# A change to a kernel

A Trainium2 kernel in raw Bass. Each change is traced through the code before it is run; then its result is given, and at the end why.

## The inputs

From the reference program:

~~~python
D_MODEL = 2048
BATCH = 1
SEQ = 256
DEPTH = 2
PLE_DIM = 256
POOL_EXPAND = 2
E_POOL = POOL_EXPAND * D_MODEL
POOL_WINDOWS = (2, 4, 8, 16)
N_POOL_GROUPS = len(POOL_WINDOWS)
G_POOL = E_POOL // N_POOL_GROUPS
N_HEADS = D_MODEL // 128
Q_RANK = 512
KV_RANK = 512
NOPE_DIM = 128
ROPE_DIM = 64
V_DIM = 128
QK_DIM = NOPE_DIM + ROPE_DIM
E_MLA = N_HEADS * V_DIM
ROPE_THETA = 10000.0
Q_BLOCK = 128
SM_SCALE = QK_DIM ** -0.5
NEG_INF = -1e30
EPS = 1e-6
N_POOL_LAYERS = (DEPTH + 1) // 2
N_MLA_LAYERS = DEPTH // 2
MLA_IN_DIM = Q_RANK + KV_RANK + ROPE_DIM + E_MLA
DEPTH_2 = 1
MEM_LEN = 256
HEAD_DIM = 64
A_WIDTH = 3 * D_MODEL // 8
A_HEADS = A_WIDTH // HEAD_DIM
A_PATTERNS = ((128, 1), (512, 4), (2048, 16))
B_WIDTH = D_MODEL // 4
B_HEADS = B_WIDTH // HEAD_DIM
BLOCK_Q = 128
C_HEADS = 4
C_VW = 3 * D_MODEL // 8
C_DV = C_VW // C_HEADS
C_DK = C_DV // 2
C_KW = C_HEADS * C_DK
C_GATE_RANK = 16
C_GATE_TAU = 16.0
C_CHUNK = 64
MIX_WIDTH = A_WIDTH + B_WIDTH + C_VW
def setup_inputs(seed=0):
    out = dict(first_inputs(seed))
    for name, value in second_inputs(seed + 1).items():
        if name != "x":
            out[name + "_2"] = value
    return out
def setup_inputs(seed=0):
    import zlib
    import numpy as np
    out = dict(_drawn_inputs(seed))
    spreads = {}
    factors = {'pool_scale': 2.949,
     'mla_q_norm': 4.87,
     'mla_kv_norm': 3.716,
     'ple_norm': 8.0,
     'mem_norm_2': 8.0,
     'f_bias_2': 64.0,
     'c_gate_b_2': 7.554,
     'c_norm_2': 5.779,
     'norm_cross_2': 8.0,
     'conv_b_2': 38.233,
     'norm_ffn_2': 8.0}
    for name, (base, spread) in spreads.items():
        noise = np.random.default_rng([zlib.crc32(name.encode()), seed]).standard_normal(out[name].shape)
        drawn = base * np.exp(spread * noise) if base else spread * noise
        out[name] = __import__('jax').numpy.asarray(drawn.astype(out[name].dtype))
    for name, factor in factors.items():
        out[name] = (out[name] * factor).astype(out[name].dtype)
    return out
~~~

## The kernel

This version passes the check below. Parts that the changes do not touch are left out, as marked.

~~~python
import math
from contextlib import ExitStack, contextmanager
import numpy as np
import concourse.bass as bass
from concourse import mybir
F32, F32R, I32 = mybir.dt.float32, mybir.dt.float32r, mybir.dt.int32
ACT = mybir.ActivationFunctionType
ALU = mybir.AluOpType
AXX = mybir.AxisListType.X
D = 2048
T = 256
KT = D // 128
NCH = D // 512
# ... lines 14 to 19 left out
A_W, B_W, C_KW, C_VW = 768, 512, 384, 768
A_H, B_H, C_H, C_DK, C_DV = 12, 8, 4, 96, 192
Z_W = 3 * A_W + 3 * B_W + B_H + 2 * C_KW + 2 * C_VW + 16
Z_QA, Z_KA, Z_VA = 0, A_W, 2 * A_W
Z_QB, Z_KB, Z_VB = 3 * A_W, 3 * A_W + B_W, 3 * A_W + 2 * B_W
Z_FL = 3 * A_W + 3 * B_W
# ... lines 26 to 32 left out
BUCKETS, MAX_DIST = 32, 2048
MASKED = -1e30
RAW, RING, LEAD = 8, 4, 3
LINEARS = [("pool", 160, 24), ("pool_out", 64, 4), ("proj0", 4, 4), ("gate0", 32, 4), ("mla_in", 49, 7), ("uq", 12, 6),
# ... lines 37 to 39 left out
CHUNKS_END = {n: sum(c for _, _, c in LINEARS[:k + 1]) for k, (n, _, _) in enumerate(LINEARS)}
TOTAL_UNITS = UNITS_END["down"]
GAIN_TILES = [
# ... lines 43 to 47 left out
GAIN = {name: 128 * t + sum(n for _, n in tile[:k]) for t, tile in enumerate(GAIN_TILES) for k, (name, _) in enumerate(tile)}
def shape_constants():
# ... lines 50 to 76 left out
    masks = [np.eye(128, dtype=bool)]
    for size in (128, 64, 32, 16, 8, 4, 2):
        mid = b // size * size + size // 2
        decay.append(((b >= mid) & (a >= mid) & (a <= b)) | ((b < mid) & (a > b) & (a < mid)))
        masks.append((a // size == b // size) & (b % size >= size // 2) & (a % size < size // 2))
    decay = np.stack(decay, 1).astype(np.float32).reshape(128, 9 * 128)
    masks = np.stack(masks, 1).astype(np.float32).reshape(128, 8 * 128)
# ... lines 84 to 90 stand in the diff
    def at(self, name, k=0):
        v = self.n.get(name, 0) + k
        return self.reg * self.per[name] + v if self.reg is not None and self.per.get(name) else v
    def add(self, name, k=1):
        self.n[name] = self.n.get(name, 0) + k
    @contextmanager
    def loop(self, reg, turns, **per):
        begin = dict(self.n)
        self.reg, self.per = reg, per
        yield
        got = {k: v - begin.get(k, 0) for k, v in self.n.items() if v != begin.get(k, 0)}
        assert got == {k: v for k, v in per.items() if v}, f"loop counts {got}, said {per}"
        for k, v in got.items():
            self.n[k] = begin.get(k, 0) + turns * v
        self.reg, self.per = None, {}
def units_of(nkt, width=512):
# ... lines 107 to 110 left out
def build(nc, a, out):
# ... lines 112 to 114 left out
    def S(name):
        if name not in sems:
            sems[name] = ctx.enter_context(nc.semaphore(name))
        return sems[name]
    base = (nc.sbuf_base + 63) // 64 * 64
    limit = nc.sbuf_usable_end
    def at(name, off, shape, dt=F32):
        size = int(np.prod(shape[1:])) * 4
        assert base + off + size <= limit, (name, base + off + size - limit)
        return nc.alloc_sbuf_tensor_at(name, shape, dt, offset=base + off)[:]
# ... lines 125 to 129 left out
    raw = fixed("raw", [128, RAW, 1024])
    w_hi = fixed("w_hi", [128, RING, 1024], F32R)
    w_lo = fixed("w_lo", [128, RING, 1024], F32R)
# ... lines 133 to 136 left out
    junk = fixed("junk", [128, 512])
# ... lines 138 to 140 left out
    rstd = fixed("rstd", [128, 16, 2])
# ... lines 142 to 144 left out
    def arena(name, off, shape, dt=F32):
        return at(name, A0 + off, shape, dt)
    xh = arena("x_hi", 0, [128, KT, T], F32R)
    xl = arena("x_lo", 16384, [128, KT, T], F32R)
# ... lines 149 to 190 left out
    LG_ = [arena(f"logits{j}", 7680 * j + 5632, [128, 512]) for j in range(4)]
    assert 7680 * 4 <= 32768
    nmx = arena("neg_max", 30720, [128, 4, 2])
    psm = arena("prob_sum", 30752, [128, 4, 2])
    prc = arena("prob_scale", 30784, [128, 4, 2])
# ... lines 196 to 232 stand in the diff
    fgs = arena("ffn_gate", 109568, [128, 2, 512])
    fvs = arena("ffn_val", 113664, [128, 2, 512])
    fcv = arena("ffn_conv", 117760, [128, 4, T])
    fyl = arena("ffn_y_lo", 32768, [128, FKT, T], F32R)
# ... lines 237 to 239 left out
    ps = ctx.enter_context(nc.psum_tensor("ps", [128, 8, 512], F32))[:]
    def MM(s, tt):
        return ps[:, 2 * s + tt, :]
    def TB(b):
        return ps[:, 4 + b, :]
# ... lines 245 to 255 left out
    w_in2, w_out2 = weights(a["w_in_2"][0]), weights(a["w_out_2"][0])
# ... lines 257 to 260 left out
    WB = len(WINDOWS)
    def products(eng, linear, more=0):
        eng.wait_ge(S("w_used"), UNITS_END[linear] + RING + more)
    def evacuated(eng, linear):
# ... lines 265 to 270 stand in the diff
    def banks_read(eng, t):
        for b in range(4):
            eng.wait_ge(S(f"t_free{b}"), (t.n["bank"] - b + 3) // 4 + 1)
    def gated(eng, n, chunks=4):
        eng.wait_ge(S("gated"), 2 + 4 * n + chunks)
    AT = {"mla": 0, "a": 16, "b": 28, "cross": 36, "end": 40}
    def heads_done(eng, before):
        eng.wait_ge(S("at_done"), AT[before] + 4)
# ... lines 279 to 283 left out
    def load_gains(eng, tiles, sem):
        for n in tiles:
            at_row = 0
            for name, r in GAIN_TILES[n]:
                eng.dma_start(rows[at_row:at_row + r, n, :], vectors[name].rearrange("(r c) -> r c", c=128)).then_inc(S(sem), 16)
                at_row += r
    def over_heads(eng, t, heads, step, behind=0, **per_turn):
# ... lines 291 to 304 left out
    def _(sp):
        t = Tally()
        def unit(src, kts, width):
# ... lines 308 to 312 left out
            dst = raw[:, slot, 0:n].rearrange("p (k n) -> p k n", n=width)
            sp.dma_start(dst, src).then_inc(S(f"raw_full{slot}"), 16)
            t.add("unit")
        def chunk(w, nkt, col, width=512):
            for kts in units_of(nkt, width):
                unit(w[:, kts[0]:kts[-1] + 1, bass.ds(col, width)], kts, width)
        def load(dst, src, sem):
            sp.dma_start(dst, src).then_inc(S(sem), 16)
        for tt in range(2):
            load(h[:, tt, :], a["x"][0, tt * 128:(tt + 1) * 128, :], "h_in")
        load(band.rearrange("p w n -> p (w n)"), a["c_band"], "band_in")
        with sp.Fori(0, WB) as g, t.loop(g, WB, unit=UNITS_POOL):
# ... lines 325 to 331 left out
        with sp.Fori(0, 2) as g, t.loop(g, 2, unit=32):
            for c in range(2):
                chunk(w_pout, 32, g * 1024 + c * 512)
        def columns(w, col=0):
            with sp.Fori(0, 2) as g, t.loop(g, 2, unit=16):
                for c in range(2):
                    chunk(w, KT, g * 1024 + (c * 512 + col))
# ... lines 339 to 349 left out
        with sp.Fori(0, 2) as g, t.loop(g, 2, unit=8):
            for c in range(4):
                chunk(w_ukv, 4, g * 2048 + c * 512)
        columns(w_mout)
# ... lines 354 to 364 stand in the diff
        with sp.Fori(0, 10) as g, t.loop(g, 10, unit=16):
            chunk(w_up, KT, g * 512 + D_FF)
            chunk(w_up, KT, g * 512)
        chunk(w_up, KT, 5120 + D_FF, 384)
# ... lines 369 to 372 left out
        for c in range(2):
            sp.wait_ge(S("final"), c + 1)
            load(out[0, c * 128:(c + 1) * 128, :], fout[:, c, :], "out_done")
        sp.wait_ge(S("out_done"), 32)
    @block.tensor
    def _(pe):
        t = Tally()
        pe.sem_inc(S("w_used"), RING)
        def take_bank():
            b = t.n.get("bank", 0) % 4
            pe.wait_ge(S(f"t_free{b}"), t.at(f"bank{b}", 1))
            t.add("bank")
            t.add(f"bank{b}")
            return b
        def to_bank(src, f0, tiles=2):
# ... lines 388 to 393 left out
        def xpose(src, nkt, ready=None):
# ... lines 395 to 405 left out
        def chunk(xhi, xlo, nkt, width=512, ready=None):
# ... lines 407 to 409 left out
            for kts in units:
                slot = t.n.get("unit", 0) % RING
                pe.wait_ge(S("w_lo"), t.at("unit", RAW + 1))
                for n, k in enumerate(kts):
# ... lines 414 to 417 left out
                    for tt in range(2):
                        tok = slice(tt * 128, tt * 128 + 128)
                        dst = MM(s, tt)[:, 0:width]
# ... lines 421 to 428 left out
        def first_chunk(src, source_ready=None):
            first = t.n["bank"]
            def turn(g):
                if source_ready:
                    source_ready(g)
                to_bank(src, g * 256)
            def ready(k):
                if k % 2 == 0:
                    if k // 2 + 3 < KT // 2:
                        turn(k // 2 + 3)
                    n = first + k // 2
                    pe.wait_ge(S(f"t_free{n % 4}"), n // 4 + 2)
            for g in range(3):
                turn(g)
            chunk(xh, xl, KT, ready=ready)
        def linear(src, source_ready=None):
            first_chunk(src, source_ready)
            for _ in range(3):
                chunk(xh, xl, KT)
        def columns(xhi=xh, xlo=xl, nkt=KT, turns=2, ready=None):
            with pe.Fori(0, turns) as g, t.loop(g, turns, unit=2 * len(units_of(nkt)), chunk=2, set0=1, set1=1):
                for c in range(2):
                    chunk(xhi, xlo, nkt, ready=ready if c == 0 else None)
# ... lines 452 to 466 left out
        with pe.Fori(0, WB) as g, t.loop(g, WB, unit=UNITS_POOL, chunk=6, set0=3, set1=3, bank=8, bank0=2, bank1=2,
                                         bank2=2, bank3=2):
# ... lines 469 to 497 left out
        columns(yh, yl, 32, ready=lambda k: pe.wait_ge(S("y_lo"), k // 8 + 1) if k % 8 == 0 else None)
# ... lines 499 to 509 left out
        for tt in range(2):
# ... lines 511 to 518 left out
        with pe.Fori(0, 2) as g, t.loop(g, 2, unit=8, chunk=4, set0=2, set1=2):
            for c in range(4):
                chunk(klh, kll, 4, ready=ready_kv if c == 0 else None)
        def attention(heads, d, dv, v_src, keys0=128, pe_part=False, forget=False):
            def step(j, head):
# ... lines 524 to 552 left out
                if head(1) is not None:
                    s = slot(j, 1)
                    pe.wait_ge(S("at_TE"), t.at("at", j))
                    for q, (c0, nk) in enumerate(((0, keys0), (keys0, 256))):
                        dst, tok = ps[:, s, c0:c0 + nk], slice(q * 128, q * 128 + 128)
# ... lines 558 to 571 left out
        ready_ple = last_banks(1)
        linear(gm)
        layer_end(1, ready_ple)
# ... lines 575 to 606 stand in the diff
            for m, c0 in enumerate((Z_QC, Z_KC)):
                for tt in range(2):
                    last = pe.transpose(TB(b)[0:C_DK, m * 256 + tt * 128:m * 256 + tt * 128 + 128],
                                        z[:, tt, c0 + hd * C_DK:c0 + hd * C_DK + C_DK], ident)
            last.then_inc(S("t_full"), 1)
        def decay_sums(lv):
            s = lv % 2
            if lv >= 2:
                pe.wait_ge(S("gla_e"), lv - 1)
# ... lines 616 to 620 left out
        pe.wait_ge(S("gla_in"), 48)
        decay_sums(0)
        banks_read(pe, t)
        for tt in range(2):
# ... lines 625 to 628 left out
            last.then_inc(S("t_full"), 1)
        for lv in range(8):
            if lv < 7:
                decay_sums(lv + 1)
            pe.wait_ge(S("gla_s"), lv + 1)
            for tt in range(2 if lv else 1):
                b = take_bank()
# ... lines 636 to 642 stand in the diff
        for hd in range(C_H):
            v0, v1 = (z[:, tt, Z_VC + hd * C_DV:Z_VC + (hd + 1) * C_DV] for tt in range(2))
            pe.matmul(ps[:, hd, 0:C_DV], gat[:, 0, hd, :], v0, start=True, stop=True)
# ... lines 646 to 653 stand in the diff
        xpose(cot, 4)
        ready = last_banks(2)
        for c in range(NCH):
            chunk(xh, xl, 4, ready=ready if c == 0 else None)
        first_chunk(h, lambda g: chunk_out(pe, "co", g // 2))
        def to_features(src, width, s, v):
            pe.wait_ge(S(f"mm_free{s}"), v)
# ... lines 661 to 671 left out
        with pe.Fori(0, 9) as g, t.loop(g, 9, unit=16, chunk=2, set0=1, set1=1, bank=4, bank0=1, bank1=1, bank2=1, bank3=1):
# ... lines 673 to 682 left out
    def _(act):
        t = Tally()
        def hi(k):
            for _ in range(k):
                u = t.n.get("unit", 0)
                if t.reg is not None or u < TOTAL_UNITS:
                    slot = u % RAW
                    full = 16 * (u // RAW + 1)
                    act.wait_ge(S(f"raw_full{slot}"), t.reg * (t.per["unit"] * 16 // RAW) + full if t.reg is not None else full)
                    act.wait_ge(S("w_used"), t.at("unit", 1))
                    act.activation(w_hi[:, u % RING, :], raw[:, slot, :], ACT.Copy).then_inc(S("w_hi"), 1)
                t.add("unit")
        def chunk(units):
            hi(units)
            s = t.n.get("chunk", 0) % 2
            t.add("chunk")
            act.wait_ge(S("w_used"), t.at("unit", RING - LEAD))
            return s
        def skip(units):
            hi(units)
            t.add("chunk")
        def xpose_hi(dst, nkt, g0=None):
            for g in range(nkt // 2):
                act.wait_ge(S("t_full"), t.at("bank", 1))
# ... lines 707 to 709 left out
                else:
                    for k in range(2):
                        last = act.activation(dst[:, 2 * g + k, :], bank[:, k * 256:k * 256 + 256], ACT.Copy,
# ... lines 713 to 722 stand in the diff
                for c in range(NCH):
                    square(src[:, tt, c * 512:(c + 1) * 512], sums[:, slot, tt, c:c + 1])
            act.wait_ge(S("junk_written"), t.at("junk"))
            act.sem_inc(S(f"sums{slot}"), 1)
        def first_chunk(g0=None, src=None, slot=None):
            for g in range(KT // 2):
                xpose_hi(xh[:, 2 * g:2 * g + 2, :], 2, None if g0 is None else g0 + 2 * g)
                hi(1)
                if src is not None:
                    c, tt = g // 2, g % 2
                    square(src[:, tt, c * 512:(c + 1) * 512], sums[:, slot, tt, c:c + 1])
            if src is not None:
                act.wait_ge(S("junk_written"), t.at("junk"))
                act.sem_inc(S(f"sums{slot}"), 1)
                root(slot)
            s = t.n["chunk"] % 2
            t.add("chunk")
            act.wait_ge(S("w_used"), t.at("unit", RING - LEAD))
            if src is not None:
                act.wait_ge(S(f"rstd{slot}"), 1)
            return s
# ... lines 744 to 746 left out
        def read_out(s, dst, func=ACT.Copy, scale=None, width=512):
            for tt in range(2):
                last = act.activation(dst(tt), MM(s, tt)[:, 0:width], func, scale=1.0 if scale is None else rstd[:, scale, tt:tt + 1])
            last.then_inc(S(f"mm_free{s}"), 1)
# ... lines 751 to 772 left out
        with act.Fori(0, WB) as g, t.loop(g, WB, unit=UNITS_POOL, chunk=6, bank=8):
# ... lines 774 to 781 left out
            for c in range(2):
                for k2 in range(2):
                    b = t.n["bank"] % 4
                    act.wait_ge(S("t_full"), t.at("bank", 1))
                    for k in range(2):
                        f = c * 4 + 2 * k2 + k
                        last = act.activation(y32[:, bass.ds(g * 8 + f, 1), :].rearrange("p o n -> p (o n)"),
                                              TB(b)[:, k * 256:k * 256 + 256], ACT.Copy,
                                              scale=gain[:, bass.ds(g * 8 + (GAIN["pool_scale"] + f), 1)])
# ... lines 791 to 818 left out
        with act.Fori(0, 2) as g, t.loop(g, 2, unit=16, chunk=2):
# ... lines 820 to 833 left out
        with act.Fori(0, 2) as g, t.loop(g, 2, unit=8, chunk=4):
            for c in range(4):
                read_out(chunk(2), lambda tt: kv[:, tt, bass.ds(g * 2048 + c * 512, 512)], scale=5)
        def attention(heads, d, keys0=128, pe_part=False):
            def step(j, head):
# ... lines 839 to 843 left out
                if head(0) is not None:
# ... lines 845 to 848 left out
                    act.activation(QK[s][0:d], TB(s)[0:d, :].rearrange("p (m n) -> p m n", m=2), ACT.Copy).then_inc(S("at_TE"), 1)
                if head(2) is not None:
                    s = slot(j, 2)
                    act.wait_ge(S("at_L"), t.at("at", j - 1))
                    for q, (c0, n) in enumerate(((0, keys0), (keys0, 256))):
                        last = act.activation(LG_[s][:, c0:c0 + n], LG_[s][:, c0:c0 + n], ACT.Exp, bias=nmx[:, s, q:q + 1],
                                              accum_out=psm[:, s, q:q + 1])
# ... lines 856 to 859 left out
        xpose_hi(ph, 2)
        for c in range(NCH):
            mixer_chunk(chunk(8) if c else first_chunk(), 6, c)
# ... lines 863 to 911 stand in the diff
            act.wait_ge(S("t_full"), t.at("bank", 1))
            b = t.n["bank"] % 4
            act.activation(gq[:, hd, :], TB(b)[0:C_DK, 0:256], ACT.Copy, scale=C_DK ** -0.5)
            act.activation(gk[:, hd, :], TB(b)[0:C_DK, 256:512], ACT.Copy).then_inc(S(f"t_free{b}"), 1)
# ... lines 916 to 933 stand in the diff
        products(act, "out2")
        read_out(first_chunk(GAIN["cross"], h, 10), lambda tt: cqt[:, tt, :], scale=10)
        attention(4, 128, keys0=256)
# ... lines 937 to 942 left out
        def silu_conv(width):
            act.wait_ge(S("conv_done"), t.at("conv", 1))
            act.activation(fcv[:, 0:width // 128, :], fcv[:, 0:width // 128, :], ACT.Silu).then_inc(S("conv_silu"), 1)
# ... lines 946 to 952 left out
        with act.Fori(0, 9) as g, t.loop(g, 9, unit=16, chunk=2, conv=1, bank=4):
            up_turn(512, 512)
        up_turn(512, 384)
        for n in range(4):
            act.wait_ge(S("y_pairs"), 2 * n + 2)
            act.activation(fyh[:, 8 * n:8 * n + 8, :], fy[:, 8 * n:8 * n + 8, :], ACT.Copy).then_inc(S("fy_hi"), 1)
# ... lines 959 to 971 left out
    def _(dve):
        t = Tally()
        dve.sem_inc(S("w_lo"), RAW)
        for name in ("mm_free0", "mm_free1", "t_free0", "t_free1", "t_free2", "t_free3"):
            dve.sem_inc(S(name), 1)
        dve.sem_inc(S("gated"), 2)
        dve.sem_inc(S("at_done"), 4)
        dve.sem_inc(S("at_PTE"), 4)
        def link(ins):
            ins.then_inc(S("dve_chain"), 1)
            t.add("chain")
            dve.wait_ge(S("dve_chain"), t.at("chain"))
        def lo(k):
            for _ in range(k):
                u = t.n.get("unit", 0)
                if t.reg is not None or u < TOTAL_UNITS:
                    dve.wait_ge(S("w_hi"), t.at("unit", 1))
                    dve.tensor_tensor(w_lo[:, u % RING, :], raw[:, u % RAW, :], w_hi[:, u % RING, :].bitcast(F32), ALU.subtract)\
                       .then_inc(S("w_lo"), 1)
                t.add("unit")
        def chunk(units):
            lo(units)
            s = t.n.get("chunk", 0) % 2
            t.add("chunk")
            dve.wait_ge(S("w_used"), t.at("unit", RING - LEAD))
            return s
        def skip(units):
            lo(units)
            t.add("chunk")
        def xpose_lo(dst, hi_part, nkt, g0=None):
# ... lines 1002 to 1016 left out
        def first_chunk(g0=None, slot=None, between=None):
            for g in range(KT // 2):
                k = slice(2 * g, 2 * g + 2)
                xpose_lo(xl[:, k, :], xh[:, k, :], 2, None if g0 is None else g0 + 2 * g)
                lo(1)
                if between:
                    between(g)
            if slot is not None:
                norm(slot)
            s = t.n["chunk"] % 2
            t.add("chunk")
            return s
        def mean(slot, width, cols=NCH):
# ... lines 1030 to 1035 left out
        def norm(slot, width=D):
# ... lines 1037 to 1043 left out
        for tt in range(2):
# ... lines 1045 to 1061 left out
        with dve.Fori(0, WB) as g, t.loop(g, WB, unit=UNITS_POOL, chunk=6, bank=8, xh=4):
# ... lines 1063 to 1079 left out
        def columns(turns=2, units=8):
            with dve.Fori(0, turns) as g, t.loop(g, turns, unit=2 * units, chunk=2):
                for c in range(2):
                    skip(units)
# ... lines 1084 to 1119 left out
        columns(units=16)
# ... lines 1121 to 1138 left out
        last = rope(kpe[:, :, 0:32], kpe[:, :, 32:64], rc_cos, rc_sin, [x[:, :, 0, :] for x in (ra, rb, rc_, rd)])
# ... lines 1140 to 1145 left out
        with dve.Fori(0, 2) as g, t.loop(g, 2, unit=8, chunk=4):
# ... lines 1147 to 1150 left out
        for tt in range(2):
# ... lines 1152 to 1157 left out
        def attention(heads, dv, scale, mask, put, keys0=128):
            def step(j, head):
# ... lines 1160 to 1166 left out
                if head(1) is not None:
                    s = slot(j, 1)
                    dve.wait_ge(S("at_S"), t.at("at", j))
                    for q, (c0, nk) in enumerate(((0, keys0), (keys0, 256))):
                        src, dst = ps[:, s, c0:c0 + nk], LG_[s][:, c0:c0 + nk]
# ... lines 1172 to 1178 left out
                    last.then_inc(S("at_L"), 1)
# ... lines 1180 to 1187 left out
        xpose_lo(pl, ph, 2)
        first_chunk()
        for c in range(1, NCH):
            skip(8)
# ... lines 1192 to 1222 stand in the diff
        t.add("bank", C_H)
        dve.wait_ge(S("gla_in"), 48)
        def attn_part(tt, lv, first=False):
            dve.wait_ge(S("t_full"), t.at("bank", 1))
            b = t.n["bank"] % 4
            src = TB(b).rearrange("p (h n) -> p h n", h=C_H)
            if first:
                ins = dve.tensor_tensor(gat[:, tt], src, gmask[:, 0, :].unsqueeze(1).broadcast_to([128, C_H, 128]), ALU.mult)
            elif lv == 0:
                ins = dve.tensor_copy(gat[:, 2], src)
            else:
                ins = dve.copy_predicated(gat[:, tt], gmask[:, lv, :].bitcast(I32).unsqueeze(1).broadcast_to([128, C_H, 128]), src)
            ins.then_inc(S(f"t_free{b}"), 1)
            t.add("bank")
# ... lines 1237 to 1270 stand in the diff
            add_chunk(chunk(8), c * 512)
        first_chunk(GAIN["cross"], 10)
        attention(4, 128, 128 ** -0.5, None, into(cot, 128, 0), keys0=256)
        xpose_lo(xl, xh, 4)
# ... lines 1275 to 1277 left out
        def up_turn(width, tile, then, units=8):
# ... lines 1279 to 1282 left out
            last.then_inc(S(f"mm_free{s}"), 1)
# ... lines 1284 to 1287 left out
            dve.wait_ge(S("t_full"), t.at("bank", 2))
# ... lines 1289 to 1309 left out
            for k2 in range(2):
                n = min(2, nt - 2 * k2)
                b = t.n["bank"] % 4
                ins = dve.tensor_tensor(fy[:, bass.ds(tile + 2 * k2, n), :], fcv[:, 2 * k2:2 * k2 + n, :],
# ... lines 1314 to 1319 left out
        with dve.Fori(0, 9) as g, t.loop(g, 9, unit=16, chunk=2, chain=3, bank=4, conv=1, pair=1):
# ... lines 1321 to 1336 left out
        for tt in range(2):
# ... lines 1338 to 1340 left out
    def _(pool):
        t = Tally()
        def stage(heads, d, q_src, k_src, q_cols=None, rows_src=None):
            def step(j, head):
                s = slot(j, 0)
                if head(4) is None:
                    if j == 0:
                        pool.wait_ge(S("at_done"), t.at("at", 4))
                elif rows_src is not None:
                    pool.wait_ge(S("at_S"), t.at("at", j - 3))
                else:
                    pool.wait_ge(S("at_T"), t.at("at", j - 3))
                pool.tensor_copy(SQ[s][:, :, 0:q_cols or d], q_src(head(0)))
                if rows_src is not None:
                    pool.tensor_copy(QP[s][0:2, :], rows_src(head(0)))
                pool.tensor_copy(SK[s][:, :, 0:d], k_src(head(0))).then_inc(S("at_stage"), 1)
            over_heads(pool, t, heads, step)
        def load(dst, src, sem):
            pool.dma_start(dst, src).then_inc(S(sem), 16)
# ... lines 1360 to 1367 left out
        layer_end(0)
        pool.wait_ge(S("mla_ready"), 2)
        load(ptok, tokens(a["p"][1, 0]), "ple_in1")
# ... lines 1371 to 1401 stand in the diff
        load(fgain, a["norm_final_2"].unsqueeze(0).broadcast_to([128, D]), "final_gain_in")
    ctx.close()
_INS = ["x", "p", "positions", "pre_norm", "post_norm", "pool_w_in", "pool_w_group", "pool_scale", "pool_w_out", "mla_w_in",
# ... lines 1405 to 1421 left out
~~~

## The check

Each version is built for the chip and then run in the instruction-level simulator with its race detector on. The run must end, and the outputs must be finite and agree with the reference within bounds. A version can fail by a data race, a semaphore race, a deadlock, NaN or inf, wrong values, a read of memory that it has not written, or a refusal by the build. The simulator fills memory that was never written with NaN and refuses most reads of bytes that still belong to an earlier tile.

## Change 1, to the kernel above

~~~diff
--- before.py
+++ after.py
@@ -84,7 +84,8 @@
     trio = np.concatenate([(a <= b), np.ones((128, 128), bool)], 1).astype(np.float32)
     freq = (10000.0 ** (-np.arange(0, ROPE, 2, dtype=np.float32) / np.float32(ROPE))).astype(np.float32)
     return {"ident": ident, "flip": np.ascontiguousarray(ident[::-1]), "band": band.reshape(128, 4 * 384), "causal": causal, "rel": rel, "decay": decay,
-            "masks": masks, "trio": trio, "freq": freq[None, :]}
+            "masks": masks, "trio": trio, "freq": freq[None, :],
+            "ones": np.ones((1, B_H * T), np.float32)}
 class Tally:
     def __init__(self):
         self.n, self.reg, self.per = {}, None, {}
@@ -196,37 +197,38 @@
     KVM = 115456 - 512
     memt = arena("mem_tokens", 32768, [128, 2, D])
     kvm = arena("mem_kv", KVM, [128, 2, 1024])
-    z = arena("z", 32768, [128, 2, Z_W])
-    relb = arena("rel_bias", 82112, [128, A_H, T])
-    mix = arena("mixed", 94400, [128, 2, D])
+    relb = arena("rel_bias", 32768, [128, A_H, T])
+    Z0 = 32768 + A_H * T * 4
+    z = arena("z", Z0, [128, 2, Z_W])
+    MIX0 = Z0 + 2 * Z_W * 4
+    mix = arena("mixed", MIX0, [128, 2, D])
     lgd = arena("log_decay", 110784, [128, 2, 392])
-    reltab = arena("rel_table", 0, [33, A_H])
-    relone = arena("rel_onehot", 64, [33, 384])
-    relrow = arena("rel_rows", 1600, [A_H, 384])
-    lx = arena("gate_logits", 4096, [128, 2, 392])
-    la = arena("gate_abs", 8192, [128, 2, 392])
-    lm = arena("gate_min", 12288, [128, 2, 392])
-    glt = arena("gl_T", 16384, [17, T])
-    w2a = arena("gate_w2", 18432, [17, C_KW])
-    fbias = arena("f_bias", 20480, [128, B_H])
-    flip = arena("flip", 24576, [128, 128])
-    trio = arena("running_sum", 20736, [128, 256])
-    lf8 = arena("log_forget", 21760, [128, 2, B_H])
+    la = arena("gate_abs", MIX0, [128, 2, 392])
+    lm = arena("gate_min", MIX0 + 3136, [128, 2, 392])
+    glt = arena("gl_T", MIX0 + 6272, [17, T])
+    w2a = arena("gate_w2", MIX0 + 7296, [17, C_KW])
+    trio = arena("running_sum", MIX0 + 8832, [128, 256])
+    relone = arena("rel_onehot", MIX0 + 9856, [33, 384])
+    relrow = arena("rel_rows", MIX0 + 11392, [A_H, 384])
+    flip = arena("flip", MIX0 + 12928, [128, 128])
+    reltab = arena("rel_table", MIX0 + 13440, [33, A_H])
+    fbias = arena("f_bias", MIX0 + 13504, [128, B_H])
+    lf8 = arena("log_forget", MIX0 + 13536, [128, 2, B_H])
     crow, ncrow = junk[0:B_H, 0:256], junk[0:B_H, 256:512]
     ck2 = arena("forget_k", 32768, [2, B_H, T])
-    cq2 = arena("forget_q", 32768 + 4 * Z_W, [2, B_H, T])
+    cq2 = arena("forget_q", 40960, [2, B_H, T])
+    dmat = arena("gla_sums", Z0 + 4096, [128, 9, 128])
+    gmask = arena("gla_masks", Z0 + 4 * Z_W, [128, 8, 128])
+    cnb = arena("c_norm", Z0 + 4 * Z_W + 4096, [128, C_DV])
+    assert 4096 + 9 * 512 <= 3 * A_W * 4 and 4096 + C_DV * 4 <= 3 * A_W * 4
     gq = arena("gla_q_T", 0, [96, C_H, T])
     gk = arena("gla_k_T", 4096, [96, C_H, T])
-    ge = arena("gla_decay", 8192, [96, C_H, T])
-    gqs = arena("gla_q_decayed", 12288, [96, C_H, T])
-    gks = arena("gla_k_decayed", 16384, [96, C_H, T])
+    ge = [arena(f"gla_decay{n}", o, [96, C_H, T]) for n, o in enumerate((8192, 26624))]
+    gqs = [arena(f"gla_q_decayed{n}", o, [96, C_H, T]) for n, o in enumerate((12288, 32768))]
+    gks = [arena(f"gla_k_decayed{n}", o, [96, C_H, T]) for n, o in enumerate((16384, 36864))]
     gat = arena("gla_attn", 20480, [128, 3, C_H, 128])
-    gmask = arena("gla_masks", 26624, [128, 8, 128])
-    dmat = arena("gla_sums", 32768, [128, 9, 128])
-    oc = arena("gla_out", 37376, [128, 2, C_H, C_DV])
-    cnb = arena("c_norm", 43520, [128, C_DV])
-    cst = arena("gla_stats", 44288, [128, 3, 8])
-    osq = arena("gla_squares", 32768 + 4 * Z_W, [128, 2, C_H, C_DV])
+    oc = arena("gla_out", 40960, [128, 2, C_H, C_DV])
+    cst = arena("gla_stats", 47104, [128, 3, 8])
     cqt = arena("cross_q", 32768, [128, 2, 512])
     cot = arena("cross_out", 36864, [128, 2, 512])
     fy = arena("ffn_y", 32768, [128, FKT, T])
@@ -265,6 +267,9 @@
         for back in (2, 1):
             c = CHUNKS_END[linear] - back
             eng.wait_ge(S(f"mm_free{c % 2}"), c // 2 + 2)
+    def gate_columns_out(eng):
+        n = CHUNKS_END["ckv"] + 2
+        eng.wait_ge(S(f"mm_free{n % 2}"), n // 2 + 2)
     def chunk_out(eng, linear, c):
         n = CHUNKS_END[linear] - 4 + c
         eng.wait_ge(S(f"mm_free{n % 2}"), n // 2 + 2)
@@ -354,11 +359,27 @@
         layer_end(1)
         for c in range(2):
             chunk(w_ckv, KT, c * 512)
-        with sp.Fori(0, 6) as g, t.loop(g, 6, unit=16):
+        for c in range(2):
+            chunk(w_in2, KT, c * 512)
+        gates = raw[:, t.n["unit"] % RAW, 0:KT * 48].rearrange("p (k n) -> p k n", n=48)
+        sp.wait_ge(S("w_lo"), t.at("unit", 1))
+        load(gates[:, :, 0:24], w_in2[:, 0:KT, Z_FL:Z_FL + 24], "forget_columns")
+        load(gates[:, :, 24:48], w_in2[:, 0:KT, 6144:Z_W], f"raw_full{t.n['unit'] % RAW}")
+        t.add("unit")
+        for c in range(2, 6):
+            chunk(w_in2, KT, c * 512)
+        with sp.Fori(0, 3) as g, t.loop(g, 3, unit=16):
             for c in range(2):
-                chunk(w_in2, KT, g * 1024 + c * 512)
-        chunk(w_in2, KT, 12 * 512, 24)
-        columns(w_out2)
+                chunk(w_in2, KT, g * 1024 + (c * 512 + 3072))
+        chunk(w_out2, KT, 0)
+        sp.wait_ge(S("at_L"), AT["b"])
+        sp.wait_ge(S("at_stage"), AT["b"])
+        load(ck2[0:1, :, :].rearrange("o h t -> o (h t)"), ncrow, "forget_in")
+        load(ck2[1:2, :, :].rearrange("o h t -> o (h t)"), a["c_ones"], "forget_in")
+        load(cq2[0:1, :, :].rearrange("o h t -> o (h t)"), a["c_ones"], "forget_in")
+        load(cq2[1:2, :, :].rearrange("o h t -> o (h t)"), crow, "forget_in")
+        for c in range(1, NCH):
+            chunk(w_out2, KT, c * 512)
         chunk(w_cq, KT, 0)
         for c in range(NCH):
             chunk(w_co, 4, c * 512)
@@ -575,32 +596,39 @@
         pe.wait_ge(S("mem_in"), 16)
         first_chunk(memt)
         chunk(xh, xl, KT)
+        pe.wait_ge(S("rel_tables"), 16 * 3)
+        pe.wait_ge(S("hyb_in"), 16 * 4)
+        b = take_bank()
+        pe.matmul(TB(b)[0:A_H, 0:384], reltab, relone, start=True, stop=True).then_inc(S("t_full"), 1)
         first_chunk(h, lambda g: gated(pe, 1, g // 2 + 1))
         chunk(xh, xl, KT)
-        columns(turns=5)
-        chunk(xh, xl, KT, 24)
-        evacuated(pe, "z")
-        pe.wait_ge(S("hyb_in"), 16 * 7)
-        b = take_bank()
-        pe.matmul(TB(b)[0:A_H, 0:384], reltab, relone, start=True, stop=True).then_inc(S("t_full"), 1)
+        for n in range(A_H // 2):
+            if n == 0:
+                pe.wait_ge(S("rel_in"), 16 * A_H)
+            b = take_bank()
+            pe.matmul(TB(b), flip, relb[:, 2 * n:2 * n + 2, :].rearrange("p h n -> p (h n)"), start=True, stop=True).then_inc(S("t_full"), 1)
+        chunk(xh, xl, KT, 48)
+        chunk(xh, xl, KT)
+        gate_columns_out(pe)
         b = take_bank()
         for tt in range(2):
             last = pe.transpose(TB(b)[0:16, tt * 128:tt * 128 + 128], z[:, tt, Z_GL:Z_GL + 16], ident)
         last.then_inc(S("t_full"), 1)
+        chunk(xh, xl, KT)
         banks_read(pe, t)
         for tt in range(2):
             b = take_bank()
             pe.matmul(TB(b)[:, 0:C_KW], glt[:, tt * 128:tt * 128 + 128], w2a, start=True, stop=True).then_inc(S("t_full"), 1)
+        chunk(xh, xl, KT)
         pe.wait_ge(S("log_forget"), 1)
         b = take_bank()
         pe.matmul(TB(b)[0:B_H, 0:256], lf8[:, 0, :], trio, start=True, stop=False)
         pe.matmul(TB(b)[0:B_H, 128:256], lf8[:, 1, :], trio[:, 0:128], start=False, stop=True).then_inc(S("t_full"), 1)
-        pe.wait_ge(S("rel_in"), 16 * A_H)
-        for n in range(A_H // 2):
-            b = take_bank()
-            pe.matmul(TB(b), flip, relb[:, 2 * n:2 * n + 2, :].rearrange("p h n -> p (h n)"), start=True, stop=True).then_inc(S("t_full"), 1)
+        chunk(xh, xl, KT)
+        columns(turns=3)
+        evacuated(pe, "z")
         attention(A_H, 64, 64, lambda kb, hd: z[:, kb, bass.ds(hd * 64 + Z_VA, 64)])
-        pe.wait_ge(S("forget_in"), 32)
+        pe.wait_ge(S("forget_in"), 64)
         attention(B_H, 64, 64, lambda kb, hd: z[:, kb, bass.ds(hd * 64 + Z_VB, 64)], forget=True)
         for hd in range(C_H):
             b = take_bank()
@@ -636,7 +664,7 @@
                 ktok = slice(tt * 128, tt * 128 + 128)
                 qtok = ktok if lv else slice(128, 256)
                 for hd in range(C_H):
-                    last = pe.matmul(TB(b)[:, hd * 128:hd * 128 + 128], gks[:, hd, ktok], gqs[:, hd, qtok], start=True, stop=True)
+                    last = pe.matmul(TB(b)[:, hd * 128:hd * 128 + 128], gks[lv % 2][:, hd, ktok], gqs[lv % 2][:, hd, qtok], start=True, stop=True)
                 last.then_inc(S("t_full"), 1)
         banks_read(pe, t)
         pe.wait_ge(S("gla_e"), 8)
@@ -646,8 +674,8 @@
             pe.matmul(ps[:, hd, C_DV:2 * C_DV], gat[:, 2, hd, :], v0, start=True, stop=False)
             last = pe.matmul(ps[:, hd, C_DV:2 * C_DV], gat[:, 1, hd, :], v1, start=False, stop=True)
         last.then_inc(S("gla_o"), 1)
-        pe.wait_ge(S("mix_ready"), 1)
-        linear(mix)
+        pe.wait_ge(S("gla_out_read"), 1)
+        linear(mix, lambda g: pe.wait_ge(S("mix_ready"), 1) if g == (A_W + B_W) // 256 else None)
         first_chunk(h, lambda g: chunk_out(pe, "out2", g // 2))
         evacuated(pe, "cq")
         attention(4, 128, 128, lambda kb, hd: kvm[:, kb, bass.ds(hd * 128 + 512, 128)], keys0=256)
@@ -713,10 +741,10 @@
                                               scale=gain[:, g0 + 2 * g + k:g0 + 2 * g + k + 1])
                 last.then_inc(S("x_hi"), 1)
                 t.add("bank")
-        def square(src, dst, scale=1.0):
+        def square(src, dst, scale=1.0, width=512):
             if t.n.get("junk"):
                 act.wait_ge(S("junk_written"), t.at("junk"))
-            act.activation(junk, src, ACT.Square, scale=scale, accum_out=dst).then_inc(S("junk_written"), 1)
+            act.activation(junk[:, 0:width], src, ACT.Square, scale=scale, accum_out=dst).then_inc(S("junk_written"), 1)
             t.add("junk")
         def squares(src, slot):
             for tt in range(2):
@@ -863,49 +891,50 @@
         layer_end(1, 6)
         for c in range(2):
             read_out(chunk(8) if c else first_chunk(GAIN["mem"], memt, 8), lambda tt: kvm[:, tt, c * 512:(c + 1) * 512], scale=8)
-        for c in range(2):
-            read_out(chunk(8) if c else first_chunk(GAIN["mix"], h, 9), lambda tt: z[:, tt, c * 512:(c + 1) * 512], scale=9)
-        with act.Fori(0, 5) as g, t.loop(g, 5, unit=16, chunk=2):
-            for c in range(2):
-                read_out(chunk(8), lambda tt: z[:, tt, bass.ds(g * 1024 + (c * 512 + 1024), 512)], scale=9)
-        read_out(chunk(1), lambda tt: z[:, tt, 6144:Z_W], scale=9, width=24)
-        act.wait_ge(S("t_full"), t.at("bank", 1))
-        b = t.n["bank"] % 4
-        act.activation(relrow, TB(b)[0:A_H, 0:384], ACT.Copy).then_inc(S(f"t_free{b}"), 1)
-        t.add("bank")
-        act.wait_ge(S("ones_set"), 2)
-        act.wait_ge(S("t_full"), t.at("bank", 1))
-        b = t.n["bank"] % 4
-        act.activation(glt[0:16, :], TB(b)[0:16, 0:256], ACT.Copy).then_inc(S(f"t_free{b}"), 1)
-        t.add("bank")
+        def from_bank(dst, src, *more):
+            b = t.n["bank"] % 4
+            act.wait_ge(S("t_full"), t.at("bank", 1))
+            last = act.activation(dst, TB(b)[src], ACT.Copy)
+            if more:
+                last = act.activation(more[0], TB(b)[src], ACT.Copy, scale=more[1])
+            last.then_inc(S(f"t_free{b}"), 1)
+            t.add("bank")
+        from_bank(relrow, (slice(0, A_H), slice(0, 384)))
         banks_read(act, t)
         act.dma_start(rel_scratch, relrow).then_inc(S("rel_out"), 16)
+        def z_out(s, c):
+            read_out(s, lambda tt: z[:, tt, c * 512:(c + 1) * 512], scale=9)
+        z_out(first_chunk(GAIN["mix"], h, 9), 0)
         act.wait_ge(S("rel_out"), 16)
         for hd in range(A_H):
             act.dma_start(relb[:, hd, :], bass.AP(tensor=rel_scratch.tensor, offset=hd * 384, ap=[[1, 128], [1, 256]]))\
                .then_inc(S("rel_in"), 16)
+        act.wait_ge(S("forget_columns"), 16)
+        z_out(chunk(8), 1)
+        for n in range(A_H // 2):
+            from_bank(relb[:, 2 * n:2 * n + 2, :].rearrange("p h n -> p (h n)"), (slice(0, 128), slice(0, 512)))
+        s = chunk(1)
+        for tt in range(2):
+            act.activation(la[:, tt, C_KW:C_KW + B_H], MM(s, tt)[:, 0:B_H], ACT.Copy, scale=rstd[:, 9, tt:tt + 1])
+            last = act.activation(z[:, tt, 6144:Z_W], MM(s, tt)[:, 24:48], ACT.Copy, scale=rstd[:, 9, tt:tt + 1])
+        last.then_inc(S(f"mm_free{s}"), 1)
+        z_out(chunk(8), 2)
+        act.wait_ge(S("ones_set"), 2)
+        from_bank(glt[0:16, :], (slice(0, 16), slice(0, 256)))
+        z_out(chunk(8), 3)
         t.add("bank", 2)
+        hi(3)
         act.wait_ge(S("gate_abs"), 1)
         act.activation(la, la, ACT.Exp, scale=-1.0).then_inc(S("gate_exp"), 1)
         act.wait_ge(S("gate_exp"), 1)
         act.activation(la, la, ACT.Ln, bias=1.0).then_inc(S("gate_exp"), 1)
-        act.wait_ge(S("t_full"), t.at("bank", 1))
-        b = t.n["bank"] % 4
-        act.activation(crow, TB(b)[0:B_H, 0:256], ACT.Copy)
-        act.activation(ncrow, TB(b)[0:B_H, 0:256], ACT.Copy, scale=-1.0).then_inc(S(f"t_free{b}"), 1)
-        t.add("bank")
-        for n in range(A_H // 2):
-            act.wait_ge(S("t_full"), t.at("bank", 1))
-            b = t.n["bank"] % 4
-            act.activation(relb[:, 2 * n:2 * n + 2, :].rearrange("p h n -> p (h n)"), TB(b), ACT.Copy).then_inc(S(f"t_free{b}"), 1)
-            t.add("bank")
-        banks_read(act, t)
-        act.sem_inc(S("sums_read"), 1)
+        z_out(chunk(5), 4)
+        from_bank(crow, (slice(0, B_H), slice(0, 256)), ncrow, -1.0)
+        z_out(chunk(8), 5)
+        with act.Fori(0, 3) as g, t.loop(g, 3, unit=16, chunk=2):
+            for c in range(2):
+                read_out(chunk(8), lambda tt: z[:, tt, bass.ds(g * 1024 + (c * 512 + 3072), 512)], scale=9)
         attention(A_H, 64)
-        heads_done(act, "b")
-        act.wait_ge(S("forget_ones"), 2)
-        act.dma_start(ck2[0:1, :, :].rearrange("o h t -> o (h t)"), ncrow).then_inc(S("forget_in"), 16)
-        act.dma_start(cq2[1:2, :, :].rearrange("o h t -> o (h t)"), crow).then_inc(S("forget_in"), 16)
         attention(B_H, 64)
         heads_done(act, "cross")
         for hd in range(C_H):
@@ -916,18 +945,23 @@
             t.add("bank")
         for lv in range(8):
             act.wait_ge(S("gla_d"), lv + 1)
-            if lv:
-                act.wait_ge(S("gla_s"), lv)
+            if lv >= 2:
+                act.wait_ge(S("gla_s"), lv - 1)
             s = lv % 2
-            act.activation(ge, ps[0:C_DK, 2 * s:2 * s + 2, :].rearrange("p b (h n) -> p (b h) n", h=2), ACT.Exp, scale=1.0 / 16.0)\
+            act.activation(ge[s], ps[0:C_DK, 2 * s:2 * s + 2, :].rearrange("p b (h n) -> p (b h) n", h=2), ACT.Exp, scale=1.0 / 16.0)\
                .then_inc(S("gla_e"), 1)
         for tt in range(2):
             last = act.activation(mix[:, tt, A_W + B_W:D], z[:, tt, Z_RC:Z_RC + C_VW], ACT.Silu)
         last.then_inc(S("rc_silu"), 1)
+        t.add("bank", 2 + 1 + 2 * 7)
+        act.wait_ge(S("gla_out_read"), 1)
+        for tt in range(2):
+            for hd in range(C_H):
+                square(oc[:, tt, hd, :], cst[:, 0, tt * C_H + hd:tt * C_H + hd + 1], width=C_DV)
+        act.wait_ge(S("junk_written"), t.at("junk"))
+        act.sem_inc(S("gla_squares"), 1)
         act.wait_ge(S("gla_ms"), 1)
         act.activation(cst[:, 1, :], cst[:, 0, :], ACT.Sqrt).then_inc(S("gla_root"), 1)
-        t.add("bank", 2 + 1 + 2 * 7)
-        act.wait_ge(S("gla_o"), 1)
         first_chunk()
         for c in range(1, NCH):
             skip(8)
@@ -1192,31 +1226,34 @@
         layer_end(1, 6, "mla_out")
         first_chunk(GAIN["mem"], 8)
         skip(8)
+        t.add("bank")
         first_chunk(GAIN["mix"], 9)
         skip(8)
-        columns(5)
+        t.add("bank", A_H // 2)
         skip(1)
-        evacuated(dve, "z")
-        products(dve, "z")
-        dve.wait_ge(S("hyb_in"), 16 * 7)
-        t.add("bank", 2)
-        for tt in range(2):
-            dve.tensor_tensor(lx[:, tt, C_KW:C_KW + B_H], z[:, tt, Z_FL:Z_FL + B_H], fbias, ALU.add)
+        skip(8)
+        t.add("bank")
+        skip(8)
+        gate_columns_out(dve)
+        link(dve.tensor_tensor(la[:, :, C_KW:C_KW + B_H], la[:, :, C_KW:C_KW + B_H], fbias.unsqueeze(1).broadcast_to([128, 2, B_H]), ALU.add))
         for tt in range(2):
             dve.wait_ge(S("t_full"), t.at("bank", 1))
             b = t.n["bank"] % 4
-            dve.tensor_copy(lx[:, tt, 0:C_KW], TB(b)[:, 0:C_KW]).then_inc(S(f"t_free{b}"), 1)
+            dve.tensor_copy(la[:, tt, 0:C_KW], TB(b)[:, 0:C_KW]).then_inc(S(f"t_free{b}"), 1)
             t.add("bank")
-        t.add("bank")
-        for b in range(2):
-            n = t.n["bank"] - 3 + b
-            dve.wait_ge(S(f"t_free{n % 4}"), n // 4 + 2)
-        link(dve.tensor_scalar(lm, lx, 0.0, None, ALU.min))
-        dve.scalar_tensor_tensor(la, lx, 0.0, lm, ALU.max, ALU.subtract).then_inc(S("gate_abs"), 1)
+        banks_read(dve, t)
+        link(dve.tensor_scalar(lm, la, 0.0, None, ALU.min))
+        dve.scalar_tensor_tensor(la, la, 0.0, lm, ALU.max, ALU.subtract).then_inc(S("gate_abs"), 1)
+        lo(3)
         dve.wait_ge(S("gate_exp"), 2)
         link(dve.tensor_tensor(lgd, lm, la, ALU.subtract))
         dve.tensor_scalar(lf8, lgd[:, :, C_KW:C_KW + B_H], 8.0, None, ALU.mult).then_inc(S("log_forget"), 1)
-        t.add("bank", A_H // 2)
+        skip(5)
+        t.add("bank")
+        skip(8)
+        columns(3)
+        evacuated(dve, "z")
+        products(dve, "z")
         banks_read(dve, t)
         attention(A_H, 64, 0.125, lambda hd: relb[:, bass.ds(hd, 1), :].rearrange("p o n -> p (o n)"), into(mix, 64, 0))
         attention(B_H, 64, 0.125, lambda hd: causal, into(mix, 64, A_W))
@@ -1237,34 +1274,40 @@
         for tt in range(2):
             attn_part(tt, 0, True)
         banks_read(dve, t)
+        def decayed(lv):
+            dve.wait_ge(S("gla_e"), lv + 1)
+            dve.tensor_tensor(gqs[lv % 2], gq, ge[lv % 2], ALU.mult)
+            dve.tensor_tensor(gks[lv % 2], gk, ge[lv % 2], ALU.mult).then_inc(S("gla_s"), 1)
+        decayed(0)
         for lv in range(8):
-            dve.wait_ge(S("gla_e"), lv + 1)
-            dve.tensor_tensor(gqs, gq, ge, ALU.mult)
-            dve.tensor_tensor(gks, gk, ge, ALU.mult).then_inc(S("gla_s"), 1)
+            if lv < 7:
+                decayed(lv + 1)
+            banks_read(dve, t)
             for tt in range(2 if lv else 1):
                 attn_part(tt, lv)
-            banks_read(dve, t)
         dve.wait_ge(S("gla_o"), 1)
         for tt in range(2):
             last = dve.tensor_copy(oc[:, tt], ps[:, 0:4, tt * C_DV:(tt + 1) * C_DV])
         link(last)
-        link(dve.tensor_tensor(osq, oc, oc, ALU.mult))
-        link(dve.reduce_sum(cst[:, 0, :], osq.rearrange("p t h n -> p (t h) n"), AXX))
+        dve.sem_inc(S("gla_out_read"), 1)
+        dve.wait_ge(S("gla_squares"), 1)
         dve.tensor_scalar(cst[:, 0, :], cst[:, 0, :], 1.0 / C_DV, EPS, ALU.mult, ALU.add).then_inc(S("gla_ms"), 1)
         dve.wait_ge(S("gla_root"), 1)
         link(dve.reciprocal(cst[:, 2, :], cst[:, 1, :]))
-        oc8 = oc.rearrange("p t h n -> p (t h) n")
-        link(dve.tensor_tensor(oc8, oc8, cst[:, 2, :].unsqueeze(2).broadcast_to([128, 8, C_DV]), ALU.mult))
-        link(dve.tensor_tensor(oc8, oc8, cnb.unsqueeze(1).broadcast_to([128, 8, C_DV]), ALU.mult))
-        dve.wait_ge(S("rc_silu"), 1)
-        mc = mix[:, :, A_W + B_W:D]
-        dve.tensor_tensor(mc, mc, oc.rearrange("p t h n -> p t (h n)"), ALU.mult).then_inc(S("mix_ready"), 1)
+        def gla_norm(g):
+            oc8 = oc.rearrange("p t h n -> p (t h) n")
+            if g == 0:
+                link(dve.tensor_tensor(oc8, oc8, cst[:, 2, :].unsqueeze(2).broadcast_to([128, 8, C_DV]), ALU.mult))
+            if g == 1:
+                dve.wait_ge(S("rc_gate"), 1)
+                mc = mix[:, :, A_W + B_W:D]
+                dve.tensor_tensor(mc, mc, oc.rearrange("p t h n -> p t (h n)"), ALU.mult).then_inc(S("mix_ready"), 1)
         def add_chunk(s, col):
             for tt in range(2):
                 hc = h[:, tt, bass.ds(col, 512)]
                 last = dve.tensor_tensor(hc, hc, MM(s, tt), ALU.add)
             last.then_inc(S(f"mm_free{s}"), 1)
-        s = first_chunk()
+        s = first_chunk(between=gla_norm)
         dve.wait_ge(S("w_used"), t.at("unit", RING - LEAD))
         add_chunk(s, 0)
         for c in range(1, NCH):
@@ -1371,31 +1414,33 @@
         stage(HEADS, 128, lambda hd: qt[:, :, bass.ds(hd * 192, 192)], lambda hd: kv[:, :, bass.ds(hd * 256, 128)], q_cols=192)
         layer_end(1)
         load(memt, tokens(a["mem_2"][0]), "mem_in")
-        products(pool, "z")
+        gated(pool, 1)
         pool.memset(reltab, 1.0).then_inc(S("ones_set"), 1)
         pool.memset(glt, 1.0).then_inc(S("ones_set"), 1)
-        load(relone, a["c_rel"], "hyb_in")
+        load(relone, a["c_rel"], "rel_tables")
+        load(flip, a["c_flip"], "rel_tables")
+        pool.wait_ge(S("ones_set"), 2)
+        load(reltab[0:BUCKETS, :], a["rel_table_2"], "rel_tables")
         load(w2a[0:16, :], a["c_gate_w2_2"][0], "hyb_in")
         load(w2a[16:17, :], a["c_gate_b_2"], "hyb_in")
         load(fbias, a["f_bias_2"].broadcast_to([128, B_H]), "hyb_in")
         load(trio, a["c_trio"], "hyb_in")
-        load(flip, a["c_flip"], "hyb_in")
-        pool.wait_ge(S("ones_set"), 2)
-        load(reltab[0:BUCKETS, :], a["rel_table_2"], "hyb_in")
-        pool.wait_ge(S("log_forget"), 1)
-        pool.wait_ge(S("rel_out"), 16)
-        pool.wait_ge(S("sums_read"), 1)
+        products(pool, "z")
+        evacuated(pool, "z")
         stage(A_H, 64, lambda hd: z[:, :, bass.ds(hd * 64 + Z_QA, 64)], lambda hd: z[:, :, bass.ds(hd * 64 + Z_KA, 64)])
         heads_done(pool, "b")
-        pool.memset(ck2, 1.0).then_inc(S("forget_ones"), 1)
-        pool.memset(cq2, 1.0).then_inc(S("forget_ones"), 1)
-        pool.wait_ge(S("forget_in"), 32)
-        stage(B_H, 64, lambda hd: z[:, :, bass.ds(hd * 64 + Z_QB, 64)], lambda hd: z[:, :, bass.ds(hd * 64 + Z_KB, 64)],
-              rows_src=lambda hd: cq2[:, bass.ds(hd, 1), :].rearrange("p o n -> p (o n)"))
-        heads_done(pool, "cross")
         load(gmask.rearrange("p l n -> p (l n)"), a["c_masks"], "gla_in")
         load(dmat.rearrange("p l n -> p (l n)"), a["c_decay"], "gla_in")
         load(cnb, a["c_norm_2"].broadcast_to([128, C_DV]), "gla_in")
+        pool.wait_ge(S("forget_in"), 64)
+        stage(B_H, 64, lambda hd: z[:, :, bass.ds(hd * 64 + Z_QB, 64)], lambda hd: z[:, :, bass.ds(hd * 64 + Z_KB, 64)],
+              rows_src=lambda hd: cq2[:, bass.ds(hd, 1), :].rearrange("p o n -> p (o n)"))
+        pool.wait_ge(S("gla_in"), 48)
+        pool.wait_ge(S("rc_silu"), 1)
+        mc8 = mix[:, :, A_W + B_W:D].rearrange("p t (h n) -> p t h n", n=C_DV)
+        for tt in range(2):
+            last = pool.tensor_tensor(mc8[:, tt], mc8[:, tt], cnb.unsqueeze(1).broadcast_to([128, C_H, C_DV]), ALU.mult)
+        last.then_inc(S("rc_gate"), 1)
         evacuated(pool, "cq")
         stage(4, 128, lambda hd: cqt[:, :, bass.ds(hd * 128, 128)], lambda hd: kvm[:, :, bass.ds(hd * 128, 128)])
         products(pool, "up")
~~~

### Trace

1. Hunks in diff order.
 - Constants: adds `"ones"`, shape (1, 2048).
 - Arena: `relb` moves to 32768, `z` to Z0, gate scratch into the `mix` region; `ge/gqs/gks` are doubled; `dmat/gmask/cnb` sit inside `z`.
 - `gate_columns_out`: a wait on `mm_free`.
 - SP: the gate unit becomes third with 48 columns; the forget rows become four SP DMAs.
 - PE: bias, gate and running-sum matmuls go between z chunks; `gks[lv % 2]`; `linear(mix, ...)` waits per group.
 - ACT: `square` gets a width; z evacuation is reordered; GLA squares move here.
 - DVE: gate arithmetic between chunks, `decayed(lv)` one level ahead, `gla_norm` in `first_chunk`.
 - Pool: tables load after `gated`, GLA tables after the A heads, and the `rc_gate` multiply is new.

2. Layout. Z_W = 2304+1536+8+768+1536+16 = 6168. `relb` takes 32768..45056, so Z0 = 45056. `z` is 49344 bytes, ending at 94400 = MIX0, and `mix` ends at 110784, where `lgd` starts; `lgd` ends at 113920, below KVM = 114944. Gate scratch offsets from MIX0: `la` 0..3136, `lm` ..6272, `glt` ..7296, `w2a` ..8832, `trio` ..9856, `relone` ..11392, `relrow` ..12928, `flip` ..13440, `reltab` ..13488, `fbias` 13504..13536, `lf8` ..13600. No scratch pair overlaps, and the footprint does not grow.

3. Does `memt` (32768..49152) still get read when `relb` or `z` is written? ACT's first `relb` DMA follows its `t_full` waits for the memory transposes and its own squares' `junk_written` wait. `z` chunk 0 is later still than those waits. Closed. Pool's first scratch write follows `gated(pool, 1)`, all four chunks of the earlier layer.

4. Unit order. SP sends columns 0..1023, the gate unit, chunks 2..5, then three turns at 3072 + g*1024: chunks 6..11. PE runs first, 1, gate, 2, 3, 4, 5, `columns(turns=3)`. ACT and DVE agree. The gate unit has 16*48 = 768 elements, still one unit. Its second load covers z columns 6144..6167, the first the forget logits, and ACT splits them at 0:8 and 24:48. ACT and DVE run three units ahead, so `chunk(8)` for chunk 1 converts five of its units, the gate unit and two of chunk 2. `act.wait_ge(S("forget_columns"), 16)` stands just before it. DVE reads raw after `w_hi`, so it inherits that order.

5. Can that wait deadlock? SP needs the raw slot of the unit eight back, chunk 1's unit 0. Its hi and lo were already done in `first_chunk` by the lead of three. No cycle.

6. T banks. PE takes 8 (memory), 1 (relrow), 8 (mix), 6 (flip), 1 (glt), 2 (gates), 1 (sum). ACT counts 8, 1, 8, 6, 1, then `t.add("bank", 2)`, 1. DVE counts 8, `t.add("bank")`, 8, `A_H // 2`, 1, 2, 1. All agree, and the middle additions total 11, as before.

7. Loads and waits removed. `rel_tables` is relone, flip, reltab = 48, as PE waits; `hyb_in` is four loads = 64. DVE reads `fbias` without its own wait: its `gate_columns_out` needs ACT's evacuation of the gate chunk, whose matmul PE issued after `hyb_in` 64. That wait has n = end of ckv + 2, the third z chunk, and asks n//2+2: one initial credit plus n//2+1 evacuations. `glt` row 16 is set by Pool; ACT waits `ones_set` 2, and PE's `banks_read` follows ACT.

8. Gate chain by hand. ACT after chunk 3: `hi(3)` needs PE to use chunk 4's units 0 and 1; PE has their lo parts from the lead and reaches chunk 4 after issuing the gate matmuls. DVE copies both banks, `banks_read` confirms, gives `gate_abs`, then `lo(3)`, which ACT's `hi(3)` already feeds. ACT then Exp and Ln; DVE sends `log_forget` before `skip(5)`. ACT `chunk(5)` makes units 6, 7 and 0..2 of chunk 5; DVE follows. PE needs `log_forget` only after chunk 4. 3+5 = 8 on both. No cycle.

9. Forget rows. `crow`, in `junk`, is written by ACT before z chunk 5. SP waits `at_L` and `at_stage` at AT["b"] = 28. The first means every A head's logits have been formed, so `relb` is free; the second, that Q and K are staged. `ck2` 32768..40960 and `cq2` 40960..49152 cover `relb` and z[0] columns 0..1023 (QA and part of KA): free by then. Could SP starve attention? It stops after 8 units of out2, one full raw ring, whose slots the finished z units release. Four DMAs give 64, as PE and Pool wait. Row 0 of `ck2` is the negated sum with ones below, and `cq2` is reversed, as the memset version had it. How `c_ones` is declared is in left-out lines; its key follows the naming of `c_flip`, `c_trio`.

10. GLA tables. Pool loads after `heads_done(pool, "b")`. `dmat` is z[0] columns 1024..2175, `gmask` z[1] 0..1023, `cnb` z[1] 1024..1215: all below 2304, only A's Q, K and V, finished.

11. Doubled buffers. In trip lv DVE does `decayed(lv+1)` before `attn_part(lv)`. At lv = 0 it fills set 1, fresh. At lv = 3 it fills set 0, last read by PE at level 2; the previous trip's `attn_part` waited `t_full` for both of those. At lv = 7 nothing is added. ACT level 5 rewrites ge[1] after `gla_s` 4, meaning level 3 was consumed. DVE at trip lv needs `gla_e` lv+2, fed by PE's `decay_sums(lv+1)`, issued before PE waits `gla_s` lv+1. No cycle. `gqs[1]` and `gks[1]` lie over `ck2`, whose reads ended with head B scores. `banks_read` moved before `attn_part` orders successive `gat` updates; after the last one PE's own `banks_read` guards its read.

12. Output. `oc` and `cst` lie over the dead `cq2`, below `dmat`. DVE copies PSUM out, `link`s, raises `gla_out_read`; PE waits it before `linear(mix...)` reuses those banks, and ACT before squaring and before writing `xh`. Eight squares feed `cst[:, 0]`, index tt*4+hd, matching the `(t h)` order. `junk` then overwrites `crow`, read before PE passed `forget_in`.

13. Could `mix_ready` lock? PE asks for it at g = 1280//256 = 5, inside `ready(4)`. DVE raises it after its g = 1 transpose part and `lo(1)`, needing the first two transposed banks, which PE issued as turns 0..2, and hi parts for which PE must have used the first unit of out2, which it does before `ready(4)`. `rc_gate` comes from Pool after `rc_silu`, sent by ACT before its squares, and Pool's earlier B stage is finished. Pool's operands are SBUF fp32, none of them in PSUM, from which the Trainium skill bars GPSIMD.

14. Weighing. No fault is met in the printed lines. The riskiest new access is the SP write of `ck2`/`cq2` over `relb` and `z`, closed by `sp.wait_ge(S("at_L"), AT["b"])` and the `at_stage` wait; next is the ping-pong `gqs`/`gks`, closed by the previous trip's `attn_part` wait. The forecast is a pass, with residual risk in the left-out lines.

Verdict before the run: it passes the check (chance of passing: 82 in 100).

### Result

The version passed the check.

## Why change 1 passed

A near version failed with a data race:

~~~text
PsumBankConflict: PSUM bank conflict (core 0): Activation READ(ps) and the earlier DVE READ(ps) both use PSUM bank 0, partitions 0-31, and nothing orders them: the earlier instruction is DVE instruction #1089 and engine Activation is only synchronized with DVE instructions through #1087.
Prior Instruction I-16344 : DVE TensorCopy out=[dt.float32@gla_out_160_set+768:[[1536, 128], [1, 768]]] in=[dt.float32@ps_set+192:[[4096, 128], [512, 4], [1, 192]]]  update:S[dve_chain]++1
[cut]
~~~

From that version to this one:

~~~diff
--- before.py
+++ after.py
@@ -675,5 +675,5 @@
             last = pe.matmul(ps[:, hd, C_DV:2 * C_DV], gat[:, 1, hd, :], v1, start=False, stop=True)
         last.then_inc(S("gla_o"), 1)
-        pe.wait_ge(S("gla_out_read"), 2)
+        pe.wait_ge(S("gla_out_read"), 1)
         linear(mix, lambda g: pe.wait_ge(S("mix_ready"), 1) if g == (A_W + B_W) // 256 else None)
         first_chunk(h, lambda g: chunk_out(pe, "out2", g // 2))
@@ -955,10 +955,9 @@
         last.then_inc(S("rc_silu"), 1)
         t.add("bank", 2 + 1 + 2 * 7)
-        act.wait_ge(S("gla_o"), 1)
+        act.wait_ge(S("gla_out_read"), 1)
         for tt in range(2):
             for hd in range(C_H):
-                square(ps[:, hd, tt * C_DV:(tt + 1) * C_DV], cst[:, 0, tt * C_H + hd:tt * C_H + hd + 1], width=C_DV)
+                square(oc[:, tt, hd, :], cst[:, 0, tt * C_H + hd:tt * C_H + hd + 1], width=C_DV)
         act.wait_ge(S("junk_written"), t.at("junk"))
-        act.sem_inc(S("gla_out_read"), 1)
         act.sem_inc(S("gla_squares"), 1)
         act.wait_ge(S("gla_ms"), 1)
~~~

The place most easily broken is the head outputs left in PSUM after `last.then_inc(S("gla_o"), 1)`. Two engines need them: DVE copies `ps[:, 0:4, tt * C_DV:(tt + 1) * C_DV]` into `oc`, and ACT needs their squares.

In this version ACT waits `act.wait_ge(S("gla_out_read"), 1)` and squares `oc[:, tt, hd, :]` from SBUF. DVE raises that semaphore only after `link(last)`, so the copy has completed, and PE waits for the same count before `linear(mix, ...)` reuses the banks.

The near version let ACT start at `gla_o` and square `ps[:, hd, ...]` directly. DVE's copy starts on the same signal. The message names an Activation READ of bank 0, partitions 0-31, against DVE's TensorCopy into `gla_out` at element +768, the tt = 1 copy (4 x 192 = 768). ACT was ordered only through DVE #1087, the copy is #1089. The Activation instruction is one of the squares: among the lines that differ, they are the only ACT reads of `ps`, and the version without those reads passed.

The deciding rule is in the message and on the PSUM page: two engines may not use one bank and quadrant unordered, reads against reads included. The near version could therefore harm a chip run too, where the two reads overlap in time (not run).

The trace in hindsight. The forecast was right. Step 12 decided it: DVE "copies PSUM out, `link`s, raises `gla_out_read`" and ACT waits for it before squaring. It did not name the bank conflict of two readers, which is what that wait and the `oc` source avoid; step 14 ranked the `ck2`/`cq2` write as riskier instead. Recounted and agreeing: 45056, 94400 and 110784 in step 2, 11 bank additions in step 6, `hi(3)` plus `chunk(5)` making 8 in step 8, and turn 5 at `ready(4)` in step 13. Step 9 left the declaration of `c_ones` to left-out lines; the pass settles that for this build.

To carry over. When work on a matmul result moves to a second engine, check whether both engines read the same PSUM bank on one signal; let the second wait for the first's completed copy and read the SBUF copy.
